# A change to a kernel

A Trainium2 kernel in raw Bass. Each change is traced through the code before it is run; then its result is given, and at the end why.

## The inputs

From the reference program:

~~~python
D_MODEL = 1024
BATCH = 1
SEQ = 512
DEPTH = 1
CHUNK = 64
Q_BLOCK = 128
FOX_HEADS = 8
FOX_HEAD_DIM = 64
FOX_WIDTH = FOX_HEADS * FOX_HEAD_DIM
DIFF_HEADS = 4
DIFF_HEAD_DIM = 64
DIFF_V_DIM = 2 * DIFF_HEAD_DIM
DIFF_WIDTH = DIFF_HEADS * DIFF_V_DIM
N_BRANCH = 2
IN_COLS = 3 * FOX_WIDTH + FOX_HEADS + 3 * DIFF_WIDTH + N_BRANCH * D_MODEL
N_GROUPS = 4
EXPERTS_PER_GROUP = 8
N_EXPERTS = N_GROUPS * EXPERTS_PER_GROUP
TOP_K_EXPERT = 2
D_EXPERT = D_MODEL // 2
MOE_BLOCK = 128
EPS = 1e-6
MIX_WIDTH = D_MODEL
NSA_WIDTH = MIX_WIDTH // 2
NSA_HEAD_DIM = 64
NSA_HEADS = NSA_WIDTH // NSA_HEAD_DIM
NSA_KV_HEADS = 2
NSA_GROUP = NSA_HEADS // NSA_KV_HEADS
NSA_KV_WIDTH = NSA_KV_HEADS * NSA_HEAD_DIM
CMP_STRIDE = 16
CMP_BLOCK = 2 * CMP_STRIDE
CMP_HIDDEN = 4 * NSA_HEAD_DIM
SEL_BLOCK = 64
N_SELECT = 16
WINDOW = 512
FORCED_SCORE = 1.0e4
MLSTM_WIDTH = MIX_WIDTH - NSA_WIDTH
MLSTM_HEADS = 4
MLSTM_V_DIM = MLSTM_WIDTH // MLSTM_HEADS
MLSTM_QK_DIM = MLSTM_V_DIM // 2
def setup_inputs(seed=0):
    out = dict(first_inputs(seed))
    for name, value in second_inputs(seed + 1).items():
        if name != "x":
            out[name + "_2"] = value
    return out
def setup_inputs(seed=0):
    import zlib
    import numpy as np
    out = dict(_drawn_inputs(seed))
    spreads = {}
    factors = {'lam_q1': 8.0,
     'g_subln': 2.99,
     'b_group': 6.534,
     'b_expert': 4.48,
     'g_final': 3.643,
     'cmp_pos_k_2': 64.0,
     'cmp_pos_v_2': 7.589,
     'conv_b_2': 6.98,
     'mlstm_norm_2': 3.799,
     'mix_norm_post_2': 3.595,
     'xattn_norm_pre_2': 4.37,
     'mem_norm_2': 2.757,
     'xattn_norm_post_2': 16.22,
     'ffn_norm_pre_2': 12.398,
     'ffn_norm_post_2': 24.637}
    for name, (base, spread) in spreads.items():
        noise = np.random.default_rng([zlib.crc32(name.encode()), seed]).standard_normal(out[name].shape)
        drawn = base * np.exp(spread * noise) if base else spread * noise
        out[name] = __import__('jax').numpy.asarray(drawn.astype(out[name].dtype))
    for name, factor in factors.items():
        out[name] = (out[name] * factor).astype(out[name].dtype)
    return out
~~~

## The kernel

This version passes the check below. Parts that the changes do not touch are left out, as marked.

~~~python
from contextlib import ExitStack
from itertools import chain
import numpy as np
import concourse.bass as bass
from concourse import mybir
F32 = mybir.dt.float32
FR = mybir.dt.float32r
U32 = mybir.dt.uint32
ALU = mybir.AluOpType
ACT = mybir.ActivationFunctionType
AX = mybir.AxisListType.X
# ... lines 12 to 18 stand in the diff
KC = 4096
NA = 12352
PCOL = {}
# ... lines 22 to 26 left out
        PCOL[name] = (at, at + n)
        at += n
    return at
NPAR = param_layout()
# ... lines 31 to 43 left out
class Signals:
# ... lines 45 to 50 left out
    def sem(self, name):
        if name not in self.sems:
            self.sems[name] = self.ctx.enter_context(self.nc.semaphore(name.replace(" ", "_")))
        return self.sems[name]
    def of(self, eng):
        def done(name, *events, by=1):
# ... lines 57 to 60 left out
            return self.sem(name), by
# ... lines 62 to 79 left out
    def ends(self, stage):
        return [("end", stage, e) for e in ("pe", "ve", "se", "ge") if ("end", stage, e) in self.table]
def build(nc, io):
    with ExitStack() as ctx:
        S = Signals(nc, ctx)
        def sb(name, cols, parts=128, dt=F32):
            return ctx.enter_context(nc.sbuf_tensor(name, [parts, cols], dt))
# ... lines 87 to 91 left out
        ring0 = sb("ring0", 2 * KC)
        arena, arena_r = both("arena", KC + NA)
        Sf, Sr = both("split", 8192)
        Hf, Hr = both("h", 8192)
        OT, OTr = both("ot", 4096)
        junk = sb("junk", 2048)
        con = sb("con", NCON)
        par = sb("par", NPAR)
# ... lines 100 to 102 left out
        idx = sb("idx", 64, dt=U32)
        eidu = sb("eidu", NEX + 1, dt=U32)
        idxx = sb("idxx", 2 * NEX, dt=U32)
        PS = [ctx.enter_context(nc.psum_tensor(f"ps{i}", [128, 512], F32)) for i in range(8)]
        smat = [0]
        def small(n):
# ... lines 109 to 118 left out
        def carve(at, n):
            assert at + n <= NA, (at, n)
            return arena[:, KC + at:KC + at + n]
# ... lines 122 to 124 left out
        def thirds(ap, k):
            return ap.rearrange("p (k n) -> p k n", k=k)
        ident, ones = C("ident"), C("ones")
# ... lines 128 to 131 left out
        sw_hi, sw_lo = OTr[:, 3072:3360], OTr[:, 3360:3648]
        halves = [junk[:, 0:1024], junk[:, 1024:2048]]
# ... lines 134 to 144 stand in the diff
        def dense(job, name, c0, n, kc=8, k0=0, mode="F", group=None):
            e = len(entries)
# ... lines 147 to 155 left out
            src = io[name][k0 * 128:(k0 + kc) * 128, c0:c0 + n].rearrange("(k p) n -> p k n", p=128)
# ... lines 157 to 164 left out
        for h in range(2):
            dense(f"wo{h}", "w_o", 512 * h, 512, mode="T", group="g")
# ... lines 167 to 176 stand in the diff
        dense("cs", W2, 512, 512, group="n")
        dense("wn", W2, 1024, 256, group="n")
# ... lines 179 to 192 left out
        for c in range(6):
            n = 512 if c < 5 else 256
            dense(f"fg{c}", "w_gate_up_2", 512 * c, n, group="u")
# ... lines 196 to 202 stand in the diff
                more_first = len(place)
                place += extra_places
            if c == jobs["w1"][31]:
                lent_away = True
            if c == og_entry:
                lent_away, lent_back = False, len(place)
                place.append(2)
            if len(place) < len(entries) and not (place[c] in extra_places and len(place) >= moe_end) \
# ... lines 211 to 216 stand in the diff
            e, ks, cs, _, _ = pieces[p]
            kc, n = ks.stop - ks.start, cs.stop - cs.start
# ... lines 219 to 232 left out
        rows = carve(10240, 1024)
# ... lines 234 to 241 left out
        def carve_r(at, n):
            return arena_r[:, KC + at:KC + at + n]
# ... lines 244 to 271 left out
        w36, b36 = carve(7168, 288), carve(7456, 36)
        R = [7500]
# ... lines 274 to 280 left out
        def Cr(name):
            a, b = DCOL[name]
# ... lines 283 to 292 stand in the diff
        m1, m2, p32, ed = v3(1), v3(1), v3(32), v3(1)
        O8, e8, W8, rk8, q8 = v3(32, 8), v3(1, 8), v3(1, 8), v3(1, 8), v3(32, 8)
        O1, O2, wa, wb = O8[:, 0:4, :], O8[:, 4:8, :], W8[:, 0:4, :], W8[:, 4:8, :]
        Cn, Ck5 = v3(32, 5), v3(32, 5)
        Ck, cnt = Ck5[:, 0:4, :], Ck5[:, 4, :]
        B8 = rt(8 * 64).rearrange("p (t w n) -> p t w n", t=8, w=2)
        R8 = v3(CAP, 8)
        ex, t32, exs, cin = rt(32), rt(32), rt(32), rt(32)
        eid = rt(NEX + 1)
# ... lines 302 to 307 stand in the diff
            return ap[:, 0:n].rearrange("p (o n) -> p o n", o=1).broadcast_to([128, m, n])
# ... lines 309 to 359 left out
        def program(live):
# ... lines 361 to 364 left out
            def take(*key, hold=False, banks=None):
                banks = banks or pool[0]
                n = turn.get(banks, 0)
                while banks[n % len(banks)] in held:
                    n += 1
                turn[banks] = n + 1
                b = banks[n % len(banks)]
                if holder[b] is not None:
                    for w in pe_at(("free",) + holder[b]):
                        te.wait_ge(*w)
                holder[b], where[key] = key, b
                if hold:
                    held.add(b)
                return PS[b]
            def give(*key):
                held.discard(where[key])
            def bank(*key):
                return PS[where[key]]
            def mm(out, lhsT, rhs, start, stop):
                return te.matmul(out, lhsT, rhs, start=start, stop=stop)
            def mm3(out, lhsT, rhs, start, stop):
                (ah, al), (bh, bl) = lhsT, rhs
                mm(out, ah, bh, start, False)
                mm(out, ah, bl, False, False)
                return mm(out, al, bh, False, stop)
            own = [0, 0]
            def vstep(ins, *events):
                own[0] += 1
                ins.then_inc(*ve_done("vector step", ("vstep", own[0]), *events))
                for w in ve_at(("vstep", own[0])):
                    ve.wait_ge(*w)
# ... lines 396 to 410 left out
            def sp_load(e):
                view, src = entries[e]
                sp.dma_start(view(SLOT[place[e]]), src).then_inc(
                    *sp_done(f"weights in place {place[e]}", ("load", e), by=16))
# ... lines 415 to 496 left out
            def go(beats, n):
                for _ in range(n):
                    next(beats, None)
            def go_on(beats):
                for _ in beats:
                    pass
# ... lines 503 to 590 left out
                    it.then_inc(*pe_done("tiles turned", ("turned", nm, t, half)))
# ... lines 592 to 629 left out
                        *ve_done("tiles gained", ("gained", nm, t, half), ("free", "norm", nm, t, half)))
# ... lines 631 to 643 left out
            def se_small(src, n, name):
                se.copy(sw_hi[:, 0:n], src).then_inc(*se_done("small weights high", ("small high", name)))
            def ve_small(src, n, name):
                for w in ve_at(("small high", name)):
                    ve.wait_ge(*w)
                ve.tensor_tensor(sw_lo[:, 0:n], src, sw_hi[:, 0:n].bitcast(F32), ALU.subtract).then_inc(
                    *ve_done("small weights low", ("small", name)))
# ... lines 651 to 1058 left out
            def se_fox():
# ... lines 1060 to 1063 left out
                for part, u in steps(32, 2, 3, True):
# ... lines 1065 to 1076 left out
                    elif part == "E" and i == 3 and h % 4 == 3:
                        for w in se_at(("mixed", "ft", u)):
                            se.wait_ge(*w)
                        se.copy(fqT[:, h // 2, :], bank("fo", h // 2)[:, :]).then_inc(
# ... lines 1081 to 1137 left out
            def ge_gates():
# ... lines 1139 to 1142 left out
                for half in range(2):
                    for c in range(4 * half, 4 * half + 4):
                        for w in ge_at(("branch", "a", half, c % 4), ("branch", "b", half, c % 4)):
                            ge.wait_ge(*w)
                        ge.tensor_tensor(gaT[:, c, :], gaT[:, c, :], gbT[:, c, :], ALU.add).then_inc(
# ... lines 1148 to 1160 left out
            def ve_wo():
                for half in range(2):
                    def add(t):
# ... lines 1164 to 1166 left out
                        ve.tensor_tensor(xs, xs, bank(f"wo{half}", t)[:, :], ALU.add).then_inc(
# ... lines 1168 to 1170 left out
            def sp_first():
# ... lines 1172 to 1176 left out
                for t in range(4):
                    sp.dma_start(X3[:, t, :], io["x"][128 * t:128 * t + 128, :]).then_inc(
                        *sp_done(f"x tile {t}", ("x back", t), by=16))
                sp.dma_start(rc, io["rcon"]).then_inc(*sp_done("routing constants", ("rc",), by=16))
# ... lines 1181 to 1186 stand in the diff
                if task[0] == "flip" and task[2]:
                    t = task[1]
                    return ([t - 1] if t else []) + ([3] if t == 3 else [])
                return []
            def pe_router():
                for task in norm_tasks(4):
                    pe_norm("g_moe", *task)
                    for t in logits_after(task):
                        ps = take("logits", t)
                        for w in pe_at(("small", "36"), ("normlow", "g_moe", t, 0), ("normlow", "g_moe", t, 1)):
# ... lines 1197 to 1203 stand in the diff
                for w in pe_at(("rc",), ("Cn",)):
                    te.wait_ge(*w)
# ... lines 1206 to 1208 left out
                it.then_inc(*pe_done("ranks", ("ranks",)))
# ... lines 1210 to 1212 left out
                for n in range(8):
                    it = mm(ps[0:CAP, 0:64], R8[:, n, :], B8[:, n, :, :], n == 0, n == 7)
                it.then_inc(*pe_done("ranks", ("idx sum",)))
# ... lines 1216 to 1222 stand in the diff
                for w in se_at(("gx",)):
                    se.wait_ge(*w)
                se.activation(gx, gx, ACT.Exp).then_inc(*se_done("powers", ("gx exp",)))
                for w in se_at(("ed",)):
                    se.wait_ge(*w)
                se.activation(ed, ed, ACT.Exp).then_inc(*se_done("powers", ("ed exp",)))
            def ge_router():
                for w in ge_at(*S.ends("wo")):
                    ge.wait_ge(*w)
                for i in range(2):
                    ge.memset(XG[i], 0.0).then_inc(*ge_done("gather places cleared", ("cleared", i)))
# ... lines 1234 to 1236 left out
            def ve_onehot(dst, src, mx, n, mn):
# ... lines 1238 to 1240 left out
                vstep(ve.tensor_reduce(mn, dst, AX, ALU.min))
                vstep(ve.tensor_tensor(dst, io_b, mn.broadcast_to([128, 4, n]), ALU.is_equal))
# ... lines 1243 to 1249 stand in the diff
                        for w in ve_at(("logits", t)):
                            ve.wait_ge(*w)
                        vstep(ve.tensor_tensor(L[:, t, :], bank("logits", t)[:, 0:36], b36, ALU.add),
                              ("free", "logits", t))
# ... lines 1254 to 1286 left out
                vstep(ve.tensor_copy(Ck5, bank("ranks")[:, 0:160].rearrange("p (t n) -> p t n", t=5)),
                      ("free", "ranks"))
# ... lines 1289 to 1295 left out
                vstep(ve.tensor_scalar(idx[0:CAP, :], bank("idx")[0:CAP, 0:64], 8192.0, None, ALU.add),
                      ("idx",), ("free", "idx"))
            def sp_router():
                for t in range(4):
                    for w in sp_at(("normed", "g_moe", t)):
# ... lines 1301 to 1310 stand in the diff
                ge.indirect_dma_start(out=XG[b % 2][0:CAP, :], out_offset=None, in_=hd,
# ... lines 1312 to 1318 stand in the diff
                        te.wait_ge(*w)
                    for k in range(4):
                        kk = 4 * half + k
# ... lines 1322 to 1328 stand in the diff
                    gain = par[:, ga + 4 * half:ga + 4 * half + 4].rearrange("p (k o) -> p k o", o=1)\
                        .broadcast_to([128, 4, CAP])
                    for w in ve_at(("xt", b, half), *after):
                        ve.wait_ge(*w)
# ... lines 1333 to 1339 stand in the diff
                    for s in pe_at(("xd", b, 0), ("xd", b, 1), ready[w]):
                        te.wait_ge(*s)
                    for c in range(4):
                        for k in range(8):
# ... lines 1344 to 1362 stand in the diff
                    for s in pe_at(("hid", b), ready):
                        te.wait_ge(*s)
                    for k in range(4):
# ... lines 1366 to 1377 stand in the diff
                    *ve_done(f"{sig}vector copies", ("y", b, 1), ("free", "down", b, 1)))
            def ge_scatter(b, sig):
                for w in ge_at(("y", b, 0), ("y", b, 1)):
                    ge.wait_ge(*w)
                ge.indirect_dma_start(out=yd, out_offset=bass.IndirectOffsetOnAxis(ap=places(b, 1), axis=0),
                                      in_=YO[b % 2][0:CAP, :], in_offset=None, bounds_check=1023,
                                      oob_is_err=False).then_inc(
# ... lines 1385 to 1478 stand in the diff
                for b in range(32):
                    sp_used(entry_of(b, 0), entry_of(b, 1))
# ... lines 1481 to 1487 stand in the diff
                    eng.wait_ge(*w)
# ... lines 1489 to 1497 left out
            def xtake(*key):
# ... lines 1499 to 1503 left out
                xheld[b], where[key] = key, b
# ... lines 1505 to 1526 stand in the diff
                def body(b):
                    ge_gather(b, "x ", [("xt", b - 2, 1)] if b > 33 else [])
                    ge_scatter(b, "x ")
                    if b == NBLK - 1:
                        for w in ge_at(("out", b - 1), ("out", b)):
                            ge.wait_ge(*w)
                        ge.memset(XG[0][0:1, 0:1], 0.0).then_inc(*ge_done("x rows all out", ("xall",)))
                    S.close("ge", f"x {b - 32}")
                extra(ge, ge_at, body)
            def sp_extra():
                def body(b):
                    for w in range(3):
# ... lines 1539 to 1544 left out
                        src = io[name][bass.ds(e, 1), :, :] if live else io[name][0:1, :, :]
                        sp.dma_start(XW[w], src.rearrange("e (k p) n -> p (e k) n", p=128)).then_inc(
                            *sp_done(f"x weights {w}", ("xload", b, w), by=16))
                extra(sp, sp_at, body)
            def sp_combine():
                for w in sp_at(*S.ends("experts"), *EXPERTS_DONE):
                    sp.wait_ge(*w)
                sp.dma_start(gfin, io["g_final"].partition_broadcast(128)).then_inc(
# ... lines 1553 to 1597 left out
            def pe_X(job, kinds, base):
                c0 = base
                for p in jobs[job]:
                    hi, lo = piece(p)
                    for c in range(2):
                        ms = slice(128 * c, 128 * c + 128)
                        for t in range(4 if kinds[c0 + c - base] == "T" else 1):
# ... lines 1605 to 1616 left out
                            it.then_inc(*pe_done("products", ("prod X", c0 + c, t), *used))
                    c0 += 2
            def split_evac(at, eng, done, g, c, key, dst, src):
# ... lines 1620 to 1622 left out
                it.then_inc(*done("vector copies" if g == 0 else "scalar copies", (key, g), ("free", "X", c, 0)))
# ... lines 1624 to 2546 left out
        S.table, S.live = S.fresh, True
# ... lines 2548 to 2601 left out
    par = np.concatenate([
        cols(g["g_mix"]), cols(g["b_gate"]), cols(g["g_subln"]), cols(g["g_moe"]), cols(g["mix_norm_pre_2"]),
        cols(g["xattn_norm_pre_2"]), cols(g["mem_norm_2"]), cols(g["ffn_norm_pre_2"]), cols(g["mlstm_norm_2"]),
        cols(g["conv_b_2"]), cw, cols(g["cmp_pos_k_2"]), cols(g["cmp_pos_v_2"]), rows(g["b_fgate"]), rows(gb2[0]),
        rows(gb2[1])], 1)
    w2 = g["w_in_2"][0]
# ... lines 2608 to 2625 left out
def kernel(**inputs):
# ... lines 2627 to 2629 left out
    arrays, io = {}, {}
    for name, a in host_arrays(inputs).items():
        arrays[f"in_{name}"] = a
        io[name] = nc.dram_tensor(f"in_{name}", a.shape, mybir.dt.from_np(a.dtype), kind="ExternalInput").ap()
    io["out"] = nc.dram_tensor("out_0", (512, 1024), F32, kind="ExternalOutput").ap()
    io["hd"] = nc.dram_tensor("hd", (512, 1024), F32, kind="Internal").ap()
    io["yd"] = nc.dram_tensor("yd", (1024, 1024), F32, kind="Internal").ap()
    io["vd"] = nc.dram_tensor("vd", (8, 128, 1024), F32, kind="Internal").ap()
# ... lines 2638 to 2640 left out
~~~

## The check

Each version is built for the chip and then run in the instruction-level simulator with its race detector on. The run must end, and the outputs must be finite and agree with the reference within bounds. A version can fail by a data race, a semaphore race, a deadlock, NaN or inf, wrong values, a read of memory that it has not written, or a refusal by the build. The simulator fills memory that was never written with NaN and refuses most reads of bytes that still belong to an earlier tile.

## Change 1, to the kernel above

~~~diff
--- before.py
+++ after.py
@@ -12,7 +12,7 @@
 NEG = -1.0e30
 EPS = 1e-6
 LAM_INIT = 0.8 - 0.6
-CAP = 80
+CAP = 64
 NEX = 1024 // (CAP + 1)
 NLIM = -(-512 // CAP) - 1
 NBLK = 32 + NEX
@@ -134,11 +134,13 @@
         TQ = [tq[:, 0:512], tq[:, 512:1024]]
         CELL = [cells[:, 8 * i:8 * i + 8] for i in range(8)]
         PIECE = [(Sr[:, 4096 * i:4096 * i + 2048], Sr[:, 4096 * i + 2048:4096 * i + 4096]) for i in range(2)]
-        SLOT = [ring0[:, 0:KC], ring0[:, KC:2 * KC], arena[:, 0:KC], Sf[:, 0:KC], Sf[:, KC:2 * KC],
-                Hf[:, 0:KC], Hf[:, KC:2 * KC]]
+        SLOT = [ring0[:, 0:KC], ring0[:, KC:2 * KC], arena[:, 0:KC], OT[:, 0:KC]]
+        EPIECE = PIECE + [(Hr[:, 4096 * i:4096 * i + 2048], Hr[:, 4096 * i + 2048:4096 * i + 4096]) for i in range(2)]
         entries, pieces, jobs = [], [], {}
         def kview(kc, n):
             return lambda ap: ap[:, 0:kc * n].rearrange("p (k n) -> p k n", k=kc)
+        def flat(ap):
+            return ap[:, 0:KC]
         def entry(name, view, src):
             jobs.setdefault(name, []).append(len(entries))
             entries.append((view, src))
@@ -167,10 +169,10 @@
         moe_begin = len(entries)
         for b in range(32):
             for n in ("w1", "w3"):
-                entry(n, kview(8, 512), io[n][b].rearrange("(k p) n -> p k n", p=128))
+                entry(n, flat, io[n][b].rearrange("(p k) n -> p (k n)", k=8))
             if b:
-                entry("w2", kview(4, 1024), io["w2"][b - 1].rearrange("(k p) n -> p k n", p=128))
-        entry("w2", kview(4, 1024), io["w2"][31].rearrange("(k p) n -> p k n", p=128))
+                entry("w2", flat, io["w2"][b - 1].rearrange("(p k) n -> p (k n)", k=4))
+        entry("w2", flat, io["w2"][31].rearrange("(p k) n -> p (k n)", k=4))
         moe_end = len(entries)
         W2 = "w_in_2"
         dense("nq", W2, 0, 512, group="n")
@@ -196,7 +198,7 @@
             dense(f"fu{c}", "w_gate_up_2", 2816 + 512 * c, n, group="u")
         for c in range(6):
             dense(f"fd{c}", "w_down_2", 0, 1024, kc=4 if c < 5 else 2, k0=4 * c, mode="T", group="u")
-        place, follows, extra_places = [0, 1, 2], {}, range(3, 7)
+        place, follows, extra_places = [0, 1, 2], {}, range(3, 4)
         lent_away = False
         for c in range(len(entries)):
             if c == moe_begin:
@@ -211,6 +213,11 @@
                     and not (place[c] == 2 and lent_away):
                 follows[c] = len(place)
                 place.append(place[c])
+        expert_pieces = []
+        for b in range(33):
+            expert_pieces += [(w, b, m) for w in range(2) for m in range(2)] if b < 32 else []
+            expert_pieces += [(2, b - 1, m) for m in range(2)] if b else []
+        piece_at = {p: q for q, p in enumerate(expert_pieces)}
         def loaded(e):
             return entries[e][0](SLOT[place[e]])
         def piece(p):
@@ -283,10 +290,19 @@
             return rc[:, a:b]
         hd, yd = io["hd"], io["yd"]
         XG = [carve(1024 * i, 1024) for i in range(2)]
-        XT = [carve(2048 + 768 * i, 768) for i in range(2)]
-        HID = [carve(3584 + 384 * i, 384) for i in range(2)]
-        HDT = [carve(4352 + 384 * i, 384) for i in range(2)]
-        YO = [carve(5120 + 1024 * i, 1024) for i in range(2)]
+        YO = halves
+        xt_f = thirds(carve(2048, 512), 8)
+        XT2 = [thirds(carve_r(2560 + 1024 * i, 1024), 8) for i in range(2)]
+        GP, UP = [carve(4608 + 512 * i, 512) for i in range(2)], carve(5632, 512)
+        gate_h, hid_f = carve(6144, 256), carve(6400, 256)
+        hid2 = (carve_r(6656, 256), carve_r(6912, 256))
+        sw36 = (carve_r(10800, 288), carve_r(11100, 288))
+        fold = carve(11400, 64)
+        gain_moe = sb("gain_moe", 8)[:, :]
+        XT = [carve(2048 + 512 * i, 512) for i in range(2)]
+        HID = [carve(3584 + 256 * i, 256) for i in range(2)]
+        HDT = [carve(4352 + 256 * i, 256) for i in range(2)]
+        XSLOT = [Sf[:, 0:KC], Sf[:, KC:2 * KC], Hf[:, 0:KC]]
         L = rt(144).rearrange("p (t n) -> p t n", t=4)
         gm, ohg, gx, gs, gw, mg = v3(1), v3(4), v3(4), v3(1), v3(1), v3(1)
         pen, e32 = v3(4), v3(32)
@@ -302,6 +318,7 @@
         xs8, bb8, tb8, t8, rr8 = (v3(1, 8) for _ in range(5))
         OX = v3(NEX, 8)
         BX = rt(8 * 2 * NEX).rearrange("p (t w n) -> p t w n", t=8, w=2)
+        assert R[0] <= 10800
         iota, iotam = Cr("iota"), Cr("iotam")
         vals = [Cr(n).rearrange("p (t o) -> p t o", o=1) for n in ("val1", "val2")]
         def row_of(ap, n, m):
@@ -1181,6 +1198,13 @@
                 sp.dma_start(w36, io["w36"]).then_inc(*sp_done("router weights", ("w36",), by=16))
                 sp.dma_start(b36, io["b36"].partition_broadcast(128)).then_inc(
                     *sp_done("router biases", ("b36",), by=16))
+                for e in range(more_first, more_first + len(extra_places)):
+                    sp_load(e)
+                for c in range(8):
+                    a, _ = PCOL["g_moe"]
+                    src = bass.AP(io["par"].tensor, io["par"].offset + a + c, [[8 * NPAR, 16], [NPAR, 8]])
+                    sp.dma_start(gain_moe[16 * c:16 * c + 16, :], src).then_inc(
+                        *sp_done("expert gains", ("gain_moe",), by=16))
                 sp_used_jobs("wo0", "wo1")
             XADD = [("xadd", t) for t in range(4)]
             def logits_after(task):
@@ -1197,7 +1221,7 @@
                             te.wait_ge(*w)
                         for k in range(8):
                             it = mm3(ps[:, 0:36], [a[:, k, 128 * t:128 * t + 128] for a in H2],
-                                     [a[:, 36 * k:36 * k + 36] for a in (sw_hi, sw_lo)], k == 0, k == 7)
+                                     [a[:, 36 * k:36 * k + 36] for a in sw36], k == 0, k == 7)
                         it.then_inc(*pe_done("products", ("logits", t)))
                 S.close("pe", "router")
                 ps = take("ranks")
@@ -1216,7 +1240,7 @@
             def se_router():
                 for w in se_at(("w36",), *XADD, *S.ends("wo")):
                     se.wait_ge(*w)
-                se_small(w36, 288, "36")
+                se.copy(sw36[0], w36).then_inc(*se_done("small weights high", ("small high", "36")))
                 for task in norm_tasks(4):
                     se_norm("g_moe", X3, 4, H2, *task)
                 S.close("se", "router")
@@ -1243,7 +1267,12 @@
             def ve_router():
                 for w in ve_at(*S.ends("wo"), ("w36",), ("b36",)):
                     ve.wait_ge(*w)
-                ve_small(w36, 288, "36")
+                for w in ve_at(("small high", "36")):
+                    ve.wait_ge(*w)
+                ve.tensor_tensor(sw36[1], w36, sw36[0].bitcast(F32), ALU.subtract).then_inc(
+                    *ve_done("small weights low", ("small", "36")))
+                ve.tensor_tensor(fold, ident[:, 0:64], ident[:, 64:128], ALU.add).then_inc(
+                    *ve_done("folding matrix", ("fold matrix",)))
                 for task in norm_tasks(4):
                     ve_norm("g_moe", X3, 4, H2, *task, stored="stored")
                     for t in logits_after(task):
@@ -1301,10 +1330,6 @@
                         sp.wait_ge(*w)
                     sp.dma_start(hd[128 * t:128 * t + 128, :], halves[t % 2]).then_inc(
                         *sp_done(f"rows stored {t}", ("stored", t), by=16))
-                for w in sp_at(*S.ends("router")):
-                    sp.wait_ge(*w)
-                for e in range(more_first, more_first + len(extra_places)):
-                    sp_load(e)
             def ge_gather(b, x_sem, after):
                 for w in ge_at(*after):
                     ge.wait_ge(*w)
@@ -1312,7 +1337,7 @@
                                       in_offset=bass.IndirectOffsetOnAxis(ap=places(b, 0), axis=0),
                                       bounds_check=511, oob_is_err=False).then_inc(
                     *ge_done(f"{x_sem}rows in place {b % 2}", ("rows", b), by=16))
-            def pe_rows(b, take_, sig):
+            def x_pe_rows(b, take_, sig):
                 for half in range(2):
                     ps = take_("xt", b, half)
                     for w in pe_at(("rows", b)):
@@ -1322,7 +1347,7 @@
                         it = te.transpose(ps[:, CAP * k:CAP * k + CAP], XG[b % 2][0:CAP, 128 * kk:128 * kk + 128],
                                           ident[0:CAP, 0:CAP])
                     it.then_inc(*pe_done(f"{sig}rows turned", ("xt", b, half)))
-            def ve_rows(b, sig, after):
+            def x_ve_rows(b, sig, after):
                 ga = PCOL["g_moe"][0]
                 xt = thirds(XT[b % 2][:, 0:8 * CAP], 8)
                 for half in range(2):
@@ -1333,7 +1358,7 @@
                     ve.tensor_tensor(xt[:, 4 * half:4 * half + 4, :], thirds(bank("xt", b, half)[:, 0:4 * CAP], 4),
                                      gain, ALU.mult).then_inc(
                         *ve_done(f"{sig}rows gained", ("xd", b, half), ("free", "xt", b, half)))
-            def pe_up(b, take_, sig, W, ready, used):
+            def x_pe_up(b, take_, sig, W, ready, used):
                 xt = thirds(XT[b % 2][:, 0:8 * CAP], 8)
                 for w in range(2):
                     ps = take_("up", b, w)
@@ -1344,19 +1369,19 @@
                             it = mm(ps[:, c * CAP:(c + 1) * CAP], W[w][:, k, 128 * c:128 * c + 128], xt[:, k, :],
                                     k == 0, k == 7)
                     it.then_inc(*pe_done(f"{sig}expert products", ("up", b, w), used[w]))
-            def se_up(b, sig, after):
+            def x_se_up(b, sig, after):
                 m = 4 * CAP
                 for w in se_at(("up", b, 0), *after):
                     se.wait_ge(*w)
                 se.activation(HID[b % 2][:, 0:m], bank("up", b, 0)[:, 0:m], ACT.Silu).then_inc(
                     *se_done(f"{sig}gates", ("silu", b), ("free", "up", b, 0)))
-            def ve_up(b, sig, after):
+            def x_ve_up(b, sig, after):
                 m = 4 * CAP
                 for w in ve_at(("silu", b), ("up", b, 1), *after):
                     ve.wait_ge(*w)
                 ve.tensor_tensor(HDT[b % 2][:, 0:m], HID[b % 2][:, 0:m], bank("up", b, 1)[:, 0:m], ALU.mult).then_inc(
                     *ve_done(f"{sig}hidden", ("hid", b), ("free", "up", b, 1)))
-            def pe_down(b, take_, sig, W, ready, used):
+            def x_pe_down(b, take_, sig, W, ready, used):
                 h = HDT[b % 2]
                 for half in range(2):
                     ps = take_("down", b, half)
@@ -1366,12 +1391,12 @@
                         it = mm(ps[0:CAP, :], h[:, k * CAP:(k + 1) * CAP], W[:, k, 512 * half:512 * half + 512],
                                 k == 0, k == 3)
                     it.then_inc(*pe_done(f"{sig}expert rows", ("down", b, half), *([used] if half else [])))
-            def se_down(b, sig, after):
+            def x_se_down(b, sig, after):
                 for w in se_at(("down", b, 0), *after):
                     se.wait_ge(*w)
                 se.copy(YO[b % 2][0:CAP, 0:512], bank("down", b, 0)[0:CAP, :]).then_inc(
                     *se_done(f"{sig}scalar copies", ("y", b, 0), ("free", "down", b, 0)))
-            def ve_down(b, sig, after):
+            def x_ve_down(b, sig, after):
                 for w in ve_at(("down", b, 1), *after):
                     ve.wait_ge(*w)
                 ve.tensor_copy(YO[b % 2][0:CAP, 512:1024], bank("down", b, 1)[0:CAP, :]).then_inc(
@@ -1385,94 +1410,230 @@
                     *ge_done(f"{sig}rows out {b % 2}", ("out", b), by=16))
             def entry_of(b, w):
                 return jobs[("w1", "w3", "w2")[w]][b]
+            def halves_of(w, m):
+                return slice(2048 * m, 2048 * m + 2048)
+            def epiece(w, b, m):
+                k, n = (2, 1024) if w == 2 else (4, 512)
+                return [thirds(a, k) for a in EPIECE[piece_at[w, b, m] % 4]]
+            def low_by_pool(q):
+                w, _, m = expert_pieces[q]
+                return q < 4 or (w == 2 and m == 1)
+            def se_ehigh(q):
+                if q >= len(expert_pieces):
+                    return
+                w, b, m = expert_pieces[q]
+                e = entry_of(b, w)
+                first = S.ends("wo") if q < 2 else [("logits", 3)]
+                for s in se_at(("load", e), *([("epiece used", q - 4)] if q > 3 else first)):
+                    se.wait_ge(*s)
+                se.copy(EPIECE[q % 4][0], loaded(e)[:, halves_of(w, m)]).then_inc(
+                    *se_done("expert weights high", ("ehigh", q)))
+            def ve_elow(q):
+                if q >= len(expert_pieces) or low_by_pool(q):
+                    return
+                w, b, m = expert_pieces[q]
+                e, (hi, lo) = entry_of(b, w), EPIECE[q % 4]
+                for s in ve_at(("ehigh", q)):
+                    ve.wait_ge(*s)
+                ve.tensor_tensor(lo, loaded(e)[:, halves_of(w, m)], hi.bitcast(F32), ALU.subtract).then_inc(
+                    *ve_done("expert weights low", ("elow", q), ("entry used", e)))
+            def ge_elow(q):
+                if q >= len(expert_pieces) or not low_by_pool(q):
+                    return
+                w, b, m = expert_pieces[q]
+                e, (hi, lo) = entry_of(b, w), EPIECE[q % 4]
+                for s in ge_at(("ehigh", q)):
+                    ge.wait_ge(*s)
+                ge.tensor_tensor(lo, loaded(e)[:, halves_of(w, m)], hi.bitcast(F32), ALU.subtract).then_inc(
+                    *ge_done("expert weights low by pool", ("elow", q), ("entry used", e)))
+            def pe_rows(b):
+                ps = take("xt", b)
+                for w in pe_at(("rows", b)):
+                    te.wait_ge(*w)
+                for k in range(8):
+                    it = te.transpose(ps[:, CAP * k:CAP * k + CAP], XG[b % 2][0:CAP, k:1024:8], ident[0:CAP, 0:CAP])
+                it.then_inc(*pe_done("rows turned", ("xt", b)))
+            def ve_rows(b):
+                gain = gain_moe.rearrange("p (k o) -> p k o", o=1).broadcast_to([128, 8, CAP])
+                for w in ve_at(("xt", b), ("gain_moe",), *([("xlow", b - 1)] if b else [])):
+                    ve.wait_ge(*w)
+                ve.tensor_tensor(xt_f, thirds(bank("xt", b)[:, :], 8), gain, ALU.mult).then_inc(
+                    *ve_done("rows gained", ("xgain", b), ("free", "xt", b)))
+                hi = XT2[b % 2][:, :, 0:CAP]
+                for w in ve_at(("xhigh", b)):
+                    ve.wait_ge(*w)
+                ve.tensor_tensor(XT2[b % 2][:, :, CAP:2 * CAP], xt_f, hi.bitcast(F32), ALU.subtract).then_inc(
+                    *ve_done("rows low", ("xlow", b)))
+            def se_rows(b):
+                for w in se_at(("xgain", b), *([("up", b - 2, 1)] if b > 1 else [])):
+                    se.wait_ge(*w)
+                se.copy(XT2[b % 2][:, :, 0:CAP], xt_f).then_inc(*se_done("rows high", ("xhigh", b)))
+            def pe_up(b, w):
+                ps = take("up", b, w)
+                for s in pe_at(("xlow", b)):
+                    te.wait_ge(*s)
+                for m in range(2):
+                    q = piece_at[w, b, m]
+                    hi, lo = epiece(w, b, m)
+                    for s in pe_at(("elow", q)):
+                        te.wait_ge(*s)
+                    for k in range(4):
+                        x = XT2[b % 2][:, 4 * m + k, :]
+                        mm(ps[:, :], x, hi[:, k, :], m == k == 0, False)
+                        it = mm(ps[:, :], x, lo[:, k, :], False, m == 1 and k == 3)
+                    it.then_inc(*pe_done("expert products", ("epiece used", q), *([("up", b, w)] if m else [])))
+            def pe_fold(b):
+                ps = take("fold", b)
+                for s in pe_at(("g", b), ("u", b), ("fold matrix",)):
+                    te.wait_ge(*s)
+                for n, src in enumerate((GP[b % 2], UP)):
+                    for k in range(4):
+                        it = mm(ps[:, 256 * n + CAP * k:256 * n + CAP * k + CAP], src[:, k:512:4], fold, True, True)
+                it.then_inc(*pe_done("hidden turned", ("fold", b)))
+            def se_gate_rows(b):
+                for w in se_at(("up", b, 0), *([("fold", b - 2)] if b > 1 else [])):
+                    se.wait_ge(*w)
+                se.copy(GP[b % 2], bank("up", b, 0)[:, :]).then_inc(
+                    *se_done("gate rows", ("g", b), ("free", "up", b, 0)))
+            def ve_up_rows(b):
+                for w in ve_at(("up", b, 1), *([("fold", b - 1)] if b else [])):
+                    ve.wait_ge(*w)
+                ve.tensor_copy(UP, bank("up", b, 1)[:, :]).then_inc(*ve_done("up rows", ("u", b), ("free", "up", b, 1)))
+            def se_hidden(b):
+                for w in se_at(("fold", b), *([("hid", b - 1)] if b else [])):
+                    se.wait_ge(*w)
+                se.activation(gate_h, bank("fold", b)[:, 0:256], ACT.Silu).then_inc(*se_done("gates", ("silu", b)))
+                for w in se_at(("hid", b), *([("down", b - 1, 1)] if b else [])):
+                    se.wait_ge(*w)
+                se.copy(hid2[0], hid_f).then_inc(*se_done("hidden high", ("hhigh", b)))
+            def ve_hidden(b):
+                for w in ve_at(("silu", b), ("fold", b), *([("hlow", b - 1)] if b else [])):
+                    ve.wait_ge(*w)
+                ve.tensor_tensor(hid_f, gate_h, bank("fold", b)[:, 256:512], ALU.mult).then_inc(
+                    *ve_done("hidden", ("hid", b), ("free", "fold", b)))
+                for w in ve_at(("hhigh", b)):
+                    ve.wait_ge(*w)
+                ve.tensor_tensor(hid2[1], hid_f, hid2[0].bitcast(F32), ALU.subtract).then_inc(
+                    *ve_done("hidden low", ("hlow", b)))
+            def pe_down(b):
+                ps = [take("down", b, half) for half in range(2)]
+                for s in pe_at(("hlow", b)):
+                    te.wait_ge(*s)
+                for m in range(2):
+                    q = piece_at[2, b, m]
+                    hi, lo = epiece(2, b, m)
+                    for s in pe_at(("elow", q)):
+                        te.wait_ge(*s)
+                    for half in range(2):
+                        hs = slice(512 * half, 512 * half + 512)
+                        for k in range(2):
+                            h = [a[:, CAP * (2 * m + k):CAP * (2 * m + k) + CAP] for a in hid2]
+                            it = mm3(ps[half][0:CAP, :], h, (hi[:, k, hs], lo[:, k, hs]), m == k == 0, m == k == 1)
+                        used = [("epiece used", q)] if half else []
+                        if m:
+                            it.then_inc(*pe_done("expert products", ("down", b, half), *used))
+                        elif half:
+                            it.then_inc(*pe_done("expert products", *used))
+            def se_down(b):
+                for w in se_at(("down", b, 0), *([("out", b - 2)] if b > 1 else [])):
+                    se.wait_ge(*w)
+                se.copy(YO[b % 2][0:CAP, 0:512], bank("down", b, 0)[0:CAP, :]).then_inc(
+                    *se_done("scalar copies", ("y", b, 0), ("free", "down", b, 0)))
+            def ve_down(b):
+                for w in ve_at(("down", b, 1), *([("out", b - 2)] if b > 1 else [])):
+                    ve.wait_ge(*w)
+                ve.tensor_copy(YO[b % 2][0:CAP, 512:1024], bank("down", b, 1)[0:CAP, :]).then_inc(
+                    *ve_done("vector copies", ("y", b, 1), ("free", "down", b, 1)))
             def pe_experts():
-                pe_rows(0, take, "")
-                for b in range(32):
-                    if b == 16:
-                        ps = take("extra idx")
-                        for w in pe_at(("BX",)):
-                            te.wait_ge(*w)
-                        for n in range(8):
-                            it = mm(ps[0:CAP, 0:2 * NEX], R8[:, n, :], BX[:, n, :, :], n == 0, n == 7)
-                        it.then_inc(*pe_done("ranks", ("extra sum",)))
-                    es = [entry_of(b, w) for w in range(2)]
-                    pe_up(b, take, "", [loaded(e) for e in es], [("load", e) for e in es],
-                          [("entry used", e) for e in es])
-                    if b + 1 < 32:
-                        pe_rows(b + 1, take, "")
+                pe_rows(0)
+                for b in range(33):
+                    if b < 32:
+                        pe_up(b, 0)
                     if b:
-                        e = entry_of(b - 1, 2)
-                        pe_down(b - 1, take, "", loaded(e), ("load", e), ("entry used", e))
-                e = entry_of(31, 2)
-                pe_down(31, take, "", loaded(e), ("load", e), ("entry used", e))
+                        pe_fold(b - 1)
+                    if b < 31:
+                        pe_rows(b + 1)
+                    if b < 32:
+                        pe_up(b, 1)
+                    if b:
+                        pe_down(b - 1)
+                ps = take("extra idx")
+                for w in pe_at(("BX",)):
+                    te.wait_ge(*w)
+                for n in range(8):
+                    it = mm(ps[0:CAP, 0:2 * NEX], R8[:, n, :], BX[:, n, :, :], n == 0, n == 7)
+                it.then_inc(*pe_done("ranks", ("extra sum",)))
                 S.close("pe", "experts")
             def ve_experts():
-                ve_rows(0, "", [])
-                for b in range(32):
-                    if b == 16:
-                        ve_extra_places()
-                    ve_up(b, "", [("down", b - 2, 1)] if b > 1 else [])
-                    if b + 1 < 32:
-                        ve_rows(b + 1, "", [("up", b - 1, 1)] if b else [])
+                places_ = ve_extra_places()
+                ve_rows(0)
+                q = 4
+                for b in range(33):
+                    if b < 32:
+                        ve_elow(q)
+                        ve_elow(q + 1)
+                        q += 2
                     if b:
-                        ve_down(b - 1, "", [("out", b - 3)] if b > 2 else [])
-                ve_down(31, "", [("out", 29)])
+                        ve_hidden(b - 1)
+                    if b < 31:
+                        ve_rows(b + 1)
+                    if b < 32:
+                        ve_elow(q)
+                        ve_up_rows(b)
+                        ve_elow(q + 1)
+                        q += 2
+                    if b:
+                        ve_elow(q)
+                        ve_down(b - 1)
+                        ve_elow(q + 1)
+                        q += 2
+                    if 2 <= b < 30:
+                        go(places_, 1)
+                go_on(places_)
                 S.close("ve", "experts")
-            def ve_extra_places():
-                vstep(ve.tensor_scalar(ex, cnt, CAP + 0.5, None, ALU.is_ge))
-                for m in range(2, NLIM + 1):
-                    vstep(ve.tensor_scalar(t32, cnt, CAP * m + 0.5, None, ALU.is_ge))
-                    vstep(ve.tensor_tensor(ex, ex, t32, ALU.add))
-                vstep(ve.memset(t32, 0.0))
-                vstep(ve.tensor_tensor_scan(cin, ex, t32, 0.0, ALU.add, ALU.add))
-                vstep(ve.tensor_tensor(exs, cin, ex, ALU.subtract))
-                for j in range(NEX):
-                    vstep(ve.tensor_scalar(t32, cin, j + 0.5, None, ALU.is_lt))
-                    vstep(ve.tensor_reduce(eid[:, j:j + 1], t32, AX, ALU.add))
-                vstep(ve.tensor_scalar(eid[:, 0:NEX], eid[:, 0:NEX], 31.0, None, ALU.min))
-                vstep(ve.tensor_copy(eid[:, NEX:NEX + 1], cin[:, 31:32]))
-                vstep(ve.tensor_copy(eidu[:, :], eid))
-                exb = exs.rearrange("p (o n) -> p o n", o=1).broadcast_to([128, 8, 32])
-                vstep(ve.tensor_tensor(q8, O8, exb, ALU.mult))
-                vstep(ve.tensor_reduce(xs8, q8, AX, ALU.add))
-                vstep(ve.tensor_scalar(bb8, rk8, CAP - 0.5, None, ALU.is_ge))
-                vstep(ve.tensor_copy(tb8, bb8))
-                for m in range(2, NLIM + 1):
-                    vstep(ve.tensor_scalar(t8, rk8, CAP * m - 0.5, None, ALU.is_ge))
-                    vstep(ve.tensor_tensor(bb8, bb8, t8, ALU.add))
-                vstep(ve.tensor_scalar(rr8, bb8, -float(CAP), None, ALU.mult))
-                vstep(ve.tensor_tensor(rr8, rr8, rk8, ALU.add))
-                vstep(ve.tensor_tensor(bb8, bb8, xs8, ALU.add))
-                vstep(ve.tensor_tensor(bb8, bb8, tb8, ALU.mult))
-                vstep(ve.tensor_scalar(bb8, bb8, -1.0, None, ALU.add))
-                for w in ve_at(("idx sum",)):
-                    ve.wait_ge(*w)
-                vstep(ve.tensor_tensor(R8, row_of(iota, CAP, 8), rr8.broadcast_to([128, 8, CAP]), ALU.is_equal))
-                vstep(ve.tensor_tensor(OX, row_of(iota, NEX, 8), bb8.broadcast_to([128, 8, NEX]), ALU.is_equal))
-                ve.tensor_tensor(BX[:, :, 0, :], OX, vals[0].broadcast_to([128, 8, NEX]), ALU.mult)
-                vstep(ve.tensor_tensor(BX[:, :, 1, :], OX, vals[1].broadcast_to([128, 8, NEX]), ALU.mult), ("BX",))
-                for w in ve_at(("extra sum",)):
-                    ve.wait_ge(*w)
-                vstep(ve.tensor_scalar(idxx[0:CAP, :], bank("extra idx")[0:CAP, 0:2 * NEX], 8192.0, None, ALU.add),
-                      ("extra idx",), ("free", "extra idx"))
             def se_experts():
-                for b in range(32):
-                    se_up(b, "", [("hid", b - 2)] if b > 1 else [])
+                for q in range(4):
+                    se_ehigh(q)
+                se_rows(0)
+                q = 4
+                for b in range(33):
+                    if b < 32:
+                        se_ehigh(q)
+                        se_ehigh(q + 1)
+                        q += 2
                     if b:
-                        se_down(b - 1, "", [("out", b - 3)] if b > 2 else [])
-                se_down(31, "", [("out", 29)])
+                        se_hidden(b - 1)
+                    if b < 32:
+                        se_gate_rows(b)
+                    if b < 31:
+                        se_rows(b + 1)
+                    if b < 32:
+                        se_ehigh(q)
+                        se_ehigh(q + 1)
+                        q += 2
+                    if b:
+                        se_ehigh(q)
+                        se_down(b - 1)
+                        se_ehigh(q + 1)
+                        q += 2
                 S.close("se", "experts")
             def ge_experts():
+                for q in range(4):
+                    ge_elow(q)
                 for w in ge_at(("idx",), *[("stored", t) for t in range(4)], ("cleared", 0), ("cleared", 1)):
                     ge.wait_ge(*w)
                 ge_gather(0, "", [])
                 ge_gather(1, "", [])
-                for b in range(32):
-                    if b + 2 < 32:
-                        ge_gather(b + 2, "", [("xt", b, 1)])
+                q = 4
+                for b in range(33):
+                    if b < 30:
+                        ge_gather(b + 2, "", [("xt", b)])
+                    n = 2 * (b > 0) + 4 * (b < 32)
+                    for p in range(q, q + n):
+                        ge_elow(p)
+                    q += n
                     if b:
                         ge_scatter(b - 1, "")
-                ge_scatter(31, "")
                 for w in ge_at(("out", 30), ("out", 31)):
                     ge.wait_ge(*w)
             def sp_experts():
@@ -1481,7 +1642,50 @@
                     if b:
                         sp_used(entry_of(b - 1, 2))
                 sp_used(entry_of(31, 2))
-            XW = [kview(8, 512)(SLOT[3]), kview(8, 512)(SLOT[4]), kview(4, 1024)(SLOT[5])]
+            def ve_extra_places():
+                vstep(ve.tensor_scalar(ex, cnt, CAP + 0.5, None, ALU.is_ge))
+                for m in range(2, NLIM + 1):
+                    vstep(ve.tensor_scalar(t32, cnt, CAP * m + 0.5, None, ALU.is_ge))
+                    vstep(ve.tensor_tensor(ex, ex, t32, ALU.add))
+                yield True
+                vstep(ve.memset(t32, 0.0))
+                vstep(ve.tensor_tensor_scan(cin, ex, t32, 0.0, ALU.add, ALU.add))
+                vstep(ve.tensor_tensor(exs, cin, ex, ALU.subtract))
+                for j in range(NEX):
+                    vstep(ve.tensor_scalar(t32, cin, j + 0.5, None, ALU.is_lt))
+                    vstep(ve.tensor_reduce(eid[:, j:j + 1], t32, AX, ALU.add))
+                    yield True
+                vstep(ve.tensor_scalar(eid[:, 0:NEX], eid[:, 0:NEX], 31.0, None, ALU.min))
+                vstep(ve.tensor_copy(eid[:, NEX:NEX + 1], cin[:, 31:32]))
+                vstep(ve.tensor_copy(eidu[:, :], eid))
+                yield True
+                exb = exs.rearrange("p (o n) -> p o n", o=1).broadcast_to([128, 8, 32])
+                vstep(ve.tensor_tensor(q8, O8, exb, ALU.mult))
+                vstep(ve.tensor_reduce(xs8, q8, AX, ALU.add))
+                vstep(ve.tensor_scalar(bb8, rk8, CAP - 0.5, None, ALU.is_ge))
+                vstep(ve.tensor_copy(tb8, bb8))
+                yield True
+                for m in range(2, NLIM + 1):
+                    vstep(ve.tensor_scalar(t8, rk8, CAP * m - 0.5, None, ALU.is_ge))
+                    vstep(ve.tensor_tensor(bb8, bb8, t8, ALU.add))
+                yield True
+                vstep(ve.tensor_scalar(rr8, bb8, -float(CAP), None, ALU.mult))
+                vstep(ve.tensor_tensor(rr8, rr8, rk8, ALU.add))
+                vstep(ve.tensor_tensor(bb8, bb8, xs8, ALU.add))
+                vstep(ve.tensor_tensor(bb8, bb8, tb8, ALU.mult))
+                vstep(ve.tensor_scalar(bb8, bb8, -1.0, None, ALU.add))
+                for w in ve_at(("idx sum",)):
+                    ve.wait_ge(*w)
+                vstep(ve.tensor_tensor(R8, row_of(iota, CAP, 8), rr8.broadcast_to([128, 8, CAP]), ALU.is_equal))
+                vstep(ve.tensor_tensor(OX, row_of(iota, NEX, 8), bb8.broadcast_to([128, 8, NEX]), ALU.is_equal))
+                ve.tensor_tensor(BX[:, :, 0, :], OX, vals[0].broadcast_to([128, 8, NEX]), ALU.mult)
+                vstep(ve.tensor_tensor(BX[:, :, 1, :], OX, vals[1].broadcast_to([128, 8, NEX]), ALU.mult), ("BX",))
+                yield True
+                for w in ve_at(("extra sum",)):
+                    ve.wait_ge(*w)
+                vstep(ve.tensor_scalar(idxx[0:CAP, :], bank("extra idx")[0:CAP, 0:2 * NEX], 8192.0, None, ALU.add),
+                      ("extra idx",), ("free", "extra idx"))
+            XW = [kview(8, 512)(XSLOT[0]), kview(8, 512)(XSLOT[1]), kview(4, 1024)(XSLOT[2])]
             EXPERTS_DONE = [("out", 30), ("out", 31), ("extra idx",)]
             def extra(eng, at, body):
                 for w in at(*S.ends("experts"), *EXPERTS_DONE):
@@ -1505,22 +1709,22 @@
                 return PS[b]
             def pe_extra():
                 def body(b):
-                    pe_rows(b, xtake, "x ")
-                    pe_up(b, xtake, "x ", XW, [("xload", b, 0), ("xload", b, 1)], [("xused", b, 0), ("xused", b, 1)])
-                    pe_down(b, xtake, "x ", XW[2], ("xload", b, 2), ("xused", b, 2))
+                    x_pe_rows(b, xtake, "x ")
+                    x_pe_up(b, xtake, "x ", XW, [("xload", b, 0), ("xload", b, 1)], [("xused", b, 0), ("xused", b, 1)])
+                    x_pe_down(b, xtake, "x ", XW[2], ("xload", b, 2), ("xused", b, 2))
                     S.close("pe", f"x {b - 32}")
                 extra(te, pe_at, body)
             def ve_extra():
                 def body(b):
-                    ve_rows(b, "x ", [])
-                    ve_up(b, "x ", [])
-                    ve_down(b, "x ", [("out", b - 2)] if b > 33 else [])
+                    x_ve_rows(b, "x ", [])
+                    x_ve_up(b, "x ", [])
+                    x_ve_down(b, "x ", [("out", b - 2)] if b > 33 else [])
                     S.close("ve", f"x {b - 32}")
                 extra(ve, ve_at, body)
             def se_extra():
                 def body(b):
-                    se_up(b, "x ", [("hid", b - 2)] if b > 33 else [])
-                    se_down(b, "x ", [("out", b - 2)] if b > 33 else [])
+                    x_se_up(b, "x ", [("hid", b - 2)] if b > 33 else [])
+                    x_se_down(b, "x ", [("out", b - 2)] if b > 33 else [])
                     S.close("se", f"x {b - 32}")
                 extra(se, se_at, body)
             def ge_extra():
~~~

### Trace

1. Hunks in order.
 - CAP goes from 80 to 64, so NEX = 1024 // 65 = 15, NLIM = 8 - 1 = 7, NBLK = 47.
 - SLOT shrinks to four places, with place 3 = OT. EPIECE gives four hi/lo pairs over Sr and Hr.
 - Expert weights load flat as "(p k) n".
 - extra_places becomes range(3, 4). An expert_pieces list and piece_at appear.
 - The arena is recarved: xt_f, XT2, GP, UP, gate_h, hid_f, hid2, sw36, fold. YO moves to junk, and gain_moe is a new tensor.
 - The place 3 load and the gain DMA move before sp_used_jobs("wo0","wo1"). The router's small weights use sw36.
 - Old expert helpers are renamed x_*. New split-precision helpers and new experts loops for the five engines are added.
 - ve_extra_places becomes a generator. XW moves to XSLOT.

2. Carves.
 - XT2 is 2560..4608, GP 4608..5632, UP ..6144, gate_h ..6400, hid_f ..6656, hid2 6656..7168, and then w36 at 7168. These abut without overlap.
 - xt_f at 2048..2560 shares bytes with XT, and XT2, GP and UP share bytes with XT, HID and HDT. Those older names serve only the x_ path, behind `at(*S.ends("experts"), *EXPERTS_DONE)`.
 - sw36 (10800..11388) meets `rows = carve(10240, 1024)`, whose users are left out. fold ends at 11464, inside NA = 12352.

3. Weight layout. Is the gain right for "(p k)" rows? Partition 16c+j, column k reads par row 8j+k of column a+c, which is g[128c+8j+k] = g[8(16c+j)+k]. The transpose takes `XG[b % 2][0:CAP, k:1024:8]`, that is, feature 8p+k. The two match. For w2, hidden index 4p+k matches `src[:, k:512:4]`.

4. Products. x is [128,128], 64 hi columns and 64 lo columns, so output partitions 0..63 and 64..127 hold the two parts. fold = ident[:,0:64] + ident[:,64:128] adds them. The fold bank holds eight 64-column results, each `True, True`. A start clears bits, not data (the Trainium skill, PSUM page), and nothing accumulates there, so the values stay. The xt bank uses 8*64 = 512 columns, exactly one bank.

5. YO on junk: can se_down(0) overwrite rows still being stored to hd? It waits on ("down",0,0), which follows ("rows",0). That gather is issued after `*[("stored", t) for t in range(4)]`. Closed by that wait.

6. Piece order. b=0 owns q 0..3, and b=1 owns 4,5 (w1), 6,7 (w3), 8,9 (w2 of 0). For b=2 it is 10..15. The total is 4 + 31*6 + 2 = 192. Scalar makes pieces four ahead.
 - b=0: ehigh 4,5 wait for used 0,1 from pe_up(0,0). ehigh 6,7 wait for used 2,3 from pe_up(0,1).
 - b=1: ehigh 8,9 wait for used 4,5 from pe_up(1,0), then se_hidden(0) waits for fold 0, which PE issues next. ehigh 12 waits for used 8, given in pe_down(0) at m=0.
 - b=32: q starts at 194, past 192, and the helpers return.
 The piece ring itself turns without a cycle.

7. Slot release. ("entry used", e) is signalled by both halves. For w2, m=0 is lowered by Vector and m=1 by Pool (`w == 2 and m == 1`). Pool's elow(9) waits only on ehigh 9, so it does not follow Vector's elow(8). Whether one event can hold two semaphores depends on the body of done and on at, both left out. If only the last is kept, the reload of that slot would race. This is open and not decidable here.

8. Place 3 = OT is loaded before the wo entries are released. The waits at the head of that function and the readers of OT are left out.

9. Generator steps. Vector runs `if 2 <= b < 30: go(places_, 1)`, which is 28 calls of next, b = 2..29. The yields in ve_extra_places are:
 - one after the first NLIM loop: 1
 - one per j in range(NEX), inside the loop: 15, total 16
 - after the eidu copy: 17
 - after tb8: 18
 - after the second NLIM loop (outside it): 19
 - after the BX step: 20
 The n-th next stops at yield n, so next number 20, at b=21, ends just after ("BX",). Next number 21, at b=22, resumes with `for w in ve_at(("extra sum",)): ve.wait_ge(*w)`.

10. Who signals ("extra sum",)? Only pe_experts does, by `it.then_inc(*pe_done("ranks", ("extra sum",)))`. Its `ps = take("extra idx")` is at the indentation of `for b in range(33)`, hence after the trip b=32. In the removed code PE did this at b == 16 and Vector at b == 16, so the two met. Now Vector waits at the end of its trip 22 for something PE issues after trip 32.

11. Can PE reach it without Vector? After trip 22 Vector still owes ve_rows(24), up to ve_rows(31), and ve_elow(q) for later pieces. As far as Vector's signals go, PE at b=23 can issue pe_up(23,0), whose xlow 23 came in Vector's trip 22. pe_fold(22) has u 22 from the same trip. pe_rows(24) can go.
 Then pe_up(23,1) needs its pieces' lows. Pieces of b=23 start at 4 + 22*6 = 136: w1 136,137, w3 138,139, w2 140,141. Vector's trip 22 starts at q = 8 + 21*6 = 134 and covers 134..139, so 138,139 are made. pe_down(22) then needs ("hlow", 22), made by ve_hidden(22) in Vector's trip 23. Vector is blocked before that trip, so PE cannot get past there. PE is in order, so extra sum is never reached: a two-engine cycle.

12. Could data or a branch avoid it? The loops are plain Python over constants, so the schedule is fixed. Would fewer yields be counted if NEX were smaller? With NEX = 15 the total is 20 < 28. Only a total of 28 or more would keep the final wait outside the loop, in `go_on(places_)`.

13. Weighing. The possible slot race in step 7 rests on unseen bookkeeping, and places 3 and rows rest on unseen lines. The cycle Vector b=22 -> extra sum -> PE after b=32 -> hlow 22 -> Vector b=23 is printed in full and holds on every schedule. The forecast is that the kernel stops there, whether the build or the simulator reports it.

Verdict before the run: it deadlocks (chance of passing: 3 in 100).

### Result

The version was refused by the build.

~~~text
ValueError: Your last dimension for in_par ap.ap=[[124, 128]] isn't contiguous! This results in O(n) DMAs for 1 element each. Fix or silence with `dma_start(..., allow_slow_non_contiguous=True)` or `with nc.allow_non_contiguous_dma(reason=...)`, which add [1, 1] padding
  line 2842, in kernel: build(nc, io)
  line 2759, in build: block.sync(sync)
  line 2737, in sync: sp_first()
  line 1206, in sp_first: sp.dma_start(gain_moe[16 * c:16 * c + 16, :], src).then_inc(
~~~

## Why change 1 failed

Another version passed the same check. Against the failing version (the hunks that bear on the fault; 6 others are left out):

~~~diff
--- before.py
+++ after.py
@@ -1203,7 +1203,7 @@
                 for c in range(8):
                     a, _ = PCOL["g_moe"]
                     src = bass.AP(io["par"].tensor, io["par"].offset + a + c, [[8 * NPAR, 16], [NPAR, 8]])
-                    sp.dma_start(gain_moe[16 * c:16 * c + 16, :], src).then_inc(
+                    sp.dma_start(gain_moe[16 * c:16 * c + 16, :], src, allow_slow_non_contiguous=True).then_inc(
                         *sp_done("expert gains", ("gain_moe",), by=16))
                 sp_used_jobs("wo0", "wo1")
             XADD = [("xadd", t) for t in range(4)]
@@ -1587,13 +1591,13 @@
                         ve_down(b - 1)
                         ve_elow(q + 1)
                         q += 2
-                    if 2 <= b < 30:
+                    if 2 <= b < 22:
                         go(places_, 1)
                 go_on(places_)
                 S.close("ve", "experts")
             def se_experts():
-                for q in range(4):
-                    se_ehigh(q)
+                se_ehigh(2)
+                se_ehigh(3)
                 se_rows(0)
                 q = 4
                 for b in range(33):
~~~

In `sp_first`, `src = bass.AP(io["par"].tensor, io["par"].offset + a + c, [[8 * NPAR, 16], [NPAR, 8]])` gives the gain load a last dimension that steps `NPAR` elements, one whole row of `par`. The step of the outer dimension, `8 * NPAR`, equals eight inner steps. The builder therefore reports the two as one dimension of 16 * 8 = 128 elements, `[[124, 128]]`, so `NPAR` is 124. No two elements are adjacent. `sp.dma_start(gain_moe[16 * c:16 * c + 16, :], src)` carries no permission for this, and tracing stops there, while the Sync engine's program is built.

The deciding rule comes from the message: in a raw Bass kernel such as this one, `dma_start` refuses a non-contiguous last dimension unless `allow_slow_non_contiguous=True` or the context manager is given. The Trainium skill's DMA page gives the cost behind it: a strided last dimension lowers to one descriptor per element.

The repair adds the flag to that call. This only silences the check: the eight loads still move 128 single elements each, 1024 in all. The addresses were already the intended ones, so the loaded values were never at fault.

On a chip. The build refuses this version, so no program exists and nothing reaches a chip.

The trace in hindsight. Step 3 left out the fault. It worked out that partition 16c+j, column k reads row 8j+k, which is correct, and stopped at "The two match." It assumed that right addresses make an acceptable transfer and did not ask whether the DMA may be issued. The printed `[NPAR, 8]` already shows an inner step of one row with no flag on the call, so asking that would have exposed the refusal.

Step 13 then ranked the cycle as met first, although a refusal during tracing precedes any deadlock.

Two earlier steps hold slips that do not bear on the refusal. Step 1 speaks of new experts loops for five engines and of a gain DMA that moves; the diff rewrites four loops, leaves the loop of `sp_experts` as context, and adds the gain DMA as new. Step 2 says that UP shares bytes with the older names, but `HDT` ends at 4352 + 2 * 256 = 4864 and UP begins at 5632, so of XT2, GP and UP only XT2 and GP meet `XT`, `HID` or `HDT`.

The arithmetic of steps 9 to 11 recounts correctly: 20 yields, 28 calls, and Vector waiting for ("extra sum",) in trip 22 while PE needs ("hlow", 22). That fault is not run here, since the build stopped earlier. The passing version does not have it: `if 2 <= b < 22` makes exactly 20 calls, and the wait falls in `go_on(places_)` after the loop.

To carry over. When a change adds a DMA with a hand-built access pattern, check the step of its last dimension and any permission flag on the call as well as the addresses it reaches. Rank a refusal while tracing ahead of a deadlock.
